# A change to a kernel

A Trainium2 kernel in raw Bass. Each change is traced through the code before it is run; then its result is given, and at the end why.

## The inputs

From the reference program:

~~~python
D_MODEL = 1024
BATCH = 1
SEQ = 1024
DEPTH = 2
DEC_BATCH = 8
DEC_SEQ = 8
PAST_LEN = 2048
PAGE_SIZE = 128
HEAD_DIM = 64
N_HEADS_A = 8
N_KV_A = 2
N_HEADS_B = 8
N_KV_B = 8
N_ATTN_HEADS = N_HEADS_A + N_HEADS_B
WINDOW_A = 128
DILATED_BRANCHES = ((128, 1), (512, 4), (2048, 16))
WINDOW_B = 2048
BLK = 128
POOL_WINDOWS = (2, 4, 8, 16)
N_POOL_GROUPS = 4
POOL_GROUP = D_MODEL // N_POOL_GROUPS
POOL_CTX = 15
D_FF = 4 * D_MODEL
N_ATTN_LAYERS = (DEPTH + 1) // 2
N_POOL_LAYERS = DEPTH // 2
RMS_EPS = 1e-6
NEG = -1e30
Q_A = N_HEADS_A * HEAD_DIM
Q_B = N_HEADS_B * HEAD_DIM
KV_A_W = N_KV_A * HEAD_DIM
KV_B_W = N_KV_B * HEAD_DIM
D_IN = Q_A + Q_B + 2 * KV_A_W + 2 * KV_B_W
D_MIX = Q_A + Q_B
kernel_name = "hybrid_swa_sink_dilated_pool_decoder_step"
_drawn_inputs = setup_inputs
def setup_inputs(seed: int = 0) -> dict:
    key = jax.random.key(seed)
    ks = jax.random.split(key, 16)
    nrm = jax.random.normal
    f32 = jnp.float32
    buf_a = min(WINDOW_A, PAST_LEN)
    buf_b = min(WINDOW_B, PAST_LEN)
    return {
        'x_prompt': nrm(ks[0], (BATCH, SEQ, D_MODEL), f32),
        'x_sample': nrm(ks[1], (DEC_BATCH, DEC_SEQ, D_MODEL), f32),
        'cache_a_k': nrm(ks[2], (N_ATTN_LAYERS, DEC_BATCH, buf_a, N_KV_A, HEAD_DIM), f32),
        'cache_a_v': nrm(ks[3], (N_ATTN_LAYERS, DEC_BATCH, buf_a, N_KV_A, HEAD_DIM), f32),
        'cache_b_k': nrm(ks[4], (N_ATTN_LAYERS, DEC_BATCH, buf_b, N_KV_B, HEAD_DIM), f32),
        'cache_b_v': nrm(ks[5], (N_ATTN_LAYERS, DEC_BATCH, buf_b, N_KV_B, HEAD_DIM), f32),
        'state_pool': nrm(ks[6], (N_POOL_LAYERS, DEC_BATCH, POOL_CTX, D_MODEL), f32),
        'norm_g': 1.0 + 0.05 * nrm(ks[7], (DEPTH, 4, D_MODEL), f32),
        'attn_w_in': nrm(ks[8], (N_ATTN_LAYERS, D_MODEL, D_IN), f32) * D_MODEL ** -0.5,
        'attn_w_out': nrm(ks[9], (N_ATTN_LAYERS, D_MIX, D_MODEL), f32) * D_MIX ** -0.5,
        'attn_sinks': 0.5 * nrm(ks[10], (N_ATTN_LAYERS, N_HEADS_A), f32),
        'pool_w': nrm(ks[11], (N_POOL_LAYERS, N_POOL_GROUPS, POOL_GROUP, POOL_GROUP), f32) * POOL_GROUP ** -0.5,
        'pool_scale': 1.0 + 0.1 * nrm(ks[12], (N_POOL_LAYERS, D_MODEL), f32),
        'mlp_w1': nrm(ks[13], (DEPTH, D_MODEL, D_FF), f32) * D_MODEL ** -0.5,
        'mlp_w2': nrm(ks[14], (DEPTH, D_FF, D_MODEL), f32) * D_FF ** -0.5,
    }
def setup_inputs(seed=0):
    import zlib
    import numpy as np
    out = dict(_drawn_inputs(seed))
    spreads = {}
    factors = {}
    for name, (base, spread) in spreads.items():
        noise = np.random.default_rng([zlib.crc32(name.encode()), seed]).standard_normal(out[name].shape)
        drawn = base * np.exp(spread * noise) if base else spread * noise
        out[name] = __import__('jax').numpy.asarray(drawn.astype(out[name].dtype))
    for name, factor in factors.items():
        out[name] = (out[name] * factor).astype(out[name].dtype)
    return out
~~~

## The kernel

This version passes the check below. Parts that the changes do not touch are left out, as marked.

~~~python
from contextlib import ExitStack
from dataclasses import dataclass, field
import numpy as np
import concourse.bass as bass
from concourse import mybir
F32 = mybir.dt.float32
F32R = mybir.dt.float32r
BF16 = mybir.dt.bfloat16
ALU = mybir.AluOpType
ACT = mybir.ActivationFunctionType
AX = mybir.AxisListType
P = 128
D = 1024
KT = D // P
SEQ = 1024
NB = 8
NQ = 8
NS = NB * NQ
TOK = SEQ + NS
PT = SEQ // P
NT = PT + 1
TOKEN_CHUNKS = ((0, 384), (384, 384), (768, 320))
HD = 64
NH = 8
# ... lines 25 to 27 left out
FFB = 4
# ... lines 29 to 49 left out
def shape_constants():
# ... lines 51 to 56 left out
    for t in range(CT):
        pair, second = divmod(t, 2)
# ... lines 59 to 101 left out
class Core:
    def __init__(self, nc, ctx):
        self.nc, self.ctx = nc, ctx
        self.stage_sems = []
        self.ps = ctx.enter_context(nc.psum_tensor("ps", [P, 8, 512], F32))
# ... lines 107 to 109 left out
        self.both = self.sb("both", [P, NS])
        self.base = nc.sbuf_base
        self.next_stat = 0
    def sb(self, name, shape, dt=F32, ctx=None, side=None):
        return (ctx or self.ctx).enter_context(self.nc.sbuf_tensor(name, shape, dt, side=side))
    def at(self, name, offset, shape, dt=F32):
        return self.nc.alloc_sbuf_tensor_at(name, shape, dt, offset=offset)
    def sem(self, name):
        self.stage_sems.append(self.nc.alloc_semaphore(name=name))
# ... lines 119 to 127 left out
    def banks(self, first, n, width=512):
        return self.ps[:, first:first + n, :].rearrange("p a b -> p (a b)")[:, 0:n * 512 if width == 512 else width]
# ... lines 130 to 165 left out
class Turned:
    def __init__(self, core, tag, xn, ps, xT_hi, xT_lo):
        self.xn, self.ps, self.xT_hi, self.xT_lo = xn, ps, xT_hi, xT_lo
        self.turned = core.sem(tag + "turned")
        self.hi_done = core.sem(tag + "hi_done")
        self.lo_done = core.sem(tag + "lo_done")
    def wait_slot(self, dve, t):
        if t >= 2:
            dve.wait_ge(self.turned, t - 1)
    def turn(self, core, pe, pre, t):
        pe.wait_ge(pre.normed, t + 1)
        n = len(self.ps)
        if t >= n:
            pe.wait_ge(self.lo_done, t - n + 1)
# ... lines 180 to 182 left out
        last.then_inc(self.turned, 1)
    def take_hi(self, nc, act, t):
        act.wait_ge(self.turned, t + 1)
        c, new = new_columns(t)
        nc.scalar.activation(self.xT_hi[:, :, c], self.ps[t % len(self.ps)][:, :, new], ACT.Copy).then_inc(self.hi_done, 1)
    def take_lo(self, nc, dve, t):
        dve.wait_ge(self.hi_done, t + 1)
        c, new = new_columns(t)
        nc.vector.tensor_tensor(self.xT_lo[:, :, c], self.ps[t % len(self.ps)][:, :, new],
                                self.xT_hi[:, :, c].bitcast(F32), ALU.subtract).then_inc(self.lo_done, 1)
# ... lines 193 to 200 left out
class Attend:
    KEYS = In.XT_HI
    BIAS_HIGH = KEYS + CT * 2048
    PT = BIAS_HIGH + 3 * 4096
# ... lines 205 to 209 left out
    LEAST = In.K_ROWS
# ... lines 211 to 213 left out
class Sample:
# ... lines 215 to 219 left out
    KT = VA + 1024
# ... lines 221 to 228 left out
    PT = PA + 4 * P * 4
    PT_A = PT + (CT + 1) * P * 4
    SMALL = PT_A + 2 * NS * 4
# ... lines 232 to 247 left out
def in_project(core, identity, x_src, gain, w_in, xT_hi, xT_lo, qT, kaT, kbT, v, outs):
    nc = core.nc
    W = 256
    chunks = [4, 5, 6, 7, 8, 0, 1, 2, 3]
# ... lines 252 to 265 left out
    hi_done = core.sem("in_hi_done")
    lo_done = core.sem("in_lo_done")
# ... lines 268 to 296 left out
    def sync(sp):
        def load_x(t):
            if t >= xs:
                sp.wait_ge(pre.normed, t - xs + 1)
            for rows, src in token_rows(*x_src, t):
                sp.dma_start(x[rows, t % xs, :], src).then_inc(x_in[t % xs], 16)
        load_x(0)
        sp.dma_start(pre.gain, gain.partition_broadcast(P)).then_inc(pre.gain_in, 16)
        for n, c in enumerate(chunks):
# ... lines 306 to 311 left out
            if n >= 2:
                sp.wait_ge(lo_done, n - 1)
# ... lines 314 to 320 left out
            for j in range(2):
                for half in range(2):
                    src = half * W + (2 * c + j) * HD
                    dst = (2 * j + half) * HD
                    sp.dma_start(raw[:, n % 2, :, dst:dst + HD],
                                 w_rows[:, :, src:src + HD]).then_inc(raw_in[n % 2], 16)
# ... lines 327 to 330 left out
    def scalar(act, leading_parts):
        def split(n):
# ... lines 333 to 337 left out
            nc.scalar.activation(w_hi[:, n % 2], raw[:, n % 2], ACT.Copy).then_inc(hi_done, 1)
# ... lines 339 to 352 left out
        nc.scalar.activation(w_hi[:, 0, REST], raw[:, 0, REST], ACT.Copy).then_inc(hi_done, 1)
        tn.take_hi(nc, act, 0)
        square(1)
        for n in range(NKV):
# ... lines 357 to 380 left out
            if n + 2 < len(chunks):
# ... lines 382 to 388 left out
        for m in range(KT):
            act.wait_ge(q_ready, m + 1)
            for j, (c, w) in enumerate(TOKEN_CHUNKS):
# ... lines 392 to 394 left out
            if m % 2 == 1 and n < len(chunks):
# ... lines 396 to 403 left out
    def vector(dve):
        def lo(n):
            dve.wait_ge(hi_done, n + 1)
            nc.vector.tensor_tensor(w_lo[:, n % 2], raw[:, n % 2], w_hi[:, n % 2].bitcast(F32),
                                    ALU.subtract).then_inc(lo_done, 1)
# ... lines 409 to 415 left out
        nc.vector.tensor_tensor(w_lo[:, 0, FIRST], raw[:, 0, FIRST], w_hi[:, 0, FIRST].bitcast(F32),
                                ALU.subtract).then_inc(lo_first, 1)
        dve.wait_ge(hi_done, 1)
        nc.vector.tensor_tensor(w_lo[:, 0, REST], raw[:, 0, REST], w_hi[:, 0, REST].bitcast(F32),
                                ALU.subtract).then_inc(lo_done, 1)
# ... lines 421 to 424 left out
        def take_keys(i):
            n, t = divmod(i, NT)
# ... lines 427 to 435 left out
        for i in range(NT):
# ... lines 437 to 440 left out
            if i == 4:
                lo(1)
# ... lines 443 to 445 left out
        for n in range(NK):
# ... lines 447 to 449 left out
            lo(n + 2)
        for n in range(NK + 2, len(chunks)):
            lo(n)
    def tensor(pe):
# ... lines 454 to 465 left out
        for n in range(NKV):
            pe.wait_ge(lo_done, n + 1)
            for t in range(NT):
                i = n * NT + t
                if n == 0:
                    pe.wait_ge(tn.lo_done, t + 1)
# ... lines 472 to 474 left out
                for k in range(KT):
                    for a, b in ((xT_hi, w_hi), (xT_hi, w_lo), (xT_lo, w_hi)):
                        last = nc.tensor.matmul(core.ps[:, 6 + i % 2, 0:W], a[:, k, c:c + P], b[:, n % 2, k, :],
                                                start=(k == 0 and b is w_hi and a is xT_hi),
                                                stop=(k == KT - 1 and a is xT_lo))
# ... lines 480 to 484 left out
        for m in range(KT):
            n = NKV + m // 2
            pe.wait_ge(lo_done, n + 1)
# ... lines 488 to 491 left out
            for k in range(KT):
                for a, b in ((w_hi, xT_hi), (w_hi, xT_lo), (w_lo, xT_hi)):
                    lhs = a[:, n % 2, k, (m % 2) * P:(m % 2 + 1) * P]
                    for j, (c, w) in enumerate(TOKEN_CHUNKS):
                        last = nc.tensor.matmul(core.ps[:, 3 * (m % 2) + j, 0:w], lhs, b[:, k, c:c + w],
                                                start=(k == 0 and a is w_hi and b is xT_hi),
                                                stop=(k == KT - 1 and a is w_lo))
            last.then_inc(q_ready, 1)
    return InProject(sync, gpsimd, scalar, vector, tensor, lo_done, kv_taken, NKV * NT, q_ready, q_taken)
class Keys:
# ... lines 502 to 509 left out
    def pair(self, x):
        return self.tiles[:, 2 * x:2 * x + 2, :]
    def load(self, sp, b, x):
        sp.dma_start(self.pair(x).rearrange("p e c -> p (e c)"), cache_pair(self.cache["b_k"], b, x)).then_inc(
# ... lines 514 to 535 left out
def prompt_attention(core, inp, qT, qT_offset, kaT, kbT, v, prompt_bias, sinks, load_sample, q_b, q_a):
    nc = core.nc
    SB = 7
    LAG = 5
    WA, WB = 2 * P, SEQ
    HEADS = 2 * NH
# ... lines 542 to 546 left out
    neg_sink = core.at("pa_neg_sink", base + Attend.SINK + 32, [P, NH])
    k_hi = core.at("pa_k_hi", base + Attend.K_HI, [P, 1 + NH // 2, SEQ], F32R)
    k_lo = core.at("pa_k_lo", base, [P, 1 + NH // 2, TOK], F32R)
    q_hi = core.at("pa_q_hi", base + Attend.Q_HI, [P, KT, P], F32R)
    q_lo = core.at("pa_q_lo", qT_offset, [P, KT, TOK], F32R)
    probs = core.at("pa_probs", base + Attend.PROBS, [P, SB, SEQ])
    pT = core.at("pa_pT", base + Attend.PT, [P, 4, 4 * P])
    least = core.at("pa_least", base + Attend.LEAST, [P, PT, HEADS])
    den = core.at("pa_den", base + Attend.LEAST + 512, [P, PT, HEADS])
    rden = core.at("pa_rden", base + Attend.LEAST + 1024, [P, NH * HD])
    spread = core.at("pa_spread", base + Attend.SPREAD, [P, 2, 4 * P])
    sink_in = core.sem("pa_sink_in")
    tables_in = [core.sem(f"pa_tables_in{x}") for x in range(3)]
    sink_ready = core.sem("pa_sink_ready")
    hi_done = core.sem("pa_hi_done")
    lo_done = core.sem("pa_lo_done")
    scored = core.sem("pa_scored")
    biased = core.sem("pa_biased")
    exped = core.sem("pa_exped")
    rden_ready = core.sem("pa_rden_ready")
    spread_ready = core.sem("pa_spread_ready")
    turned = core.sem("pa_turned")
    copied = [core.sem("pa_copied_act"), core.sem("pa_copied_dve")]
# ... lines 570 to 588 stand in the diff
    spread_index = [n for n in range(len(groups)) if is_spread(n)]
    def before(n):
        return sum(not is_spread(m) for m in range(n))
    of_pair = {}
    for n, (u, _, _) in enumerate(groups):
        of_pair.setdefault(u, []).append(n)
    def groups_at(step):
        u = step - LAG
        mine = of_pair.get(u - u % 2, [])
        cut = (len(mine) + 1) // 2
        return mine[cut:] if u % 2 else mine[:cut]
    STEPS = U + LAG
    step_of = {n: step for step in range(STEPS) for n in groups_at(step)}
    def batches_at(step):
        return [range(n, min(n + 2, len(groups))) for n in range(0, len(groups), 2)
                if step_of[min(n + 1, len(groups) - 1)] == step]
# ... lines 605 to 656 stand in the diff
        sp.dma_start(bias_a[:].rearrange("p h c -> p (h c)"), prompt_bias[:, 0:NH * WA]).then_inc(tables_in[0], 16)
        table_b = prompt_bias[:, NH * WA:].rearrange("p (h c) -> p h c", h=NH)
        sp.wait_ge(inp.q_ready, KT)
        for x, c in ((1, slice(WB - 2 * P, WB)), (2, slice(0, WB - 2 * P))):
            sp.dma_start(bias_low[:, :, c], table_b[:, 0:5, c]).then_inc(tables_in[x], 16)
# ... lines 662 to 674 stand in the diff
    def high_piece(n):
# ... lines 676 to 683 stand in the diff
                wait_for_scores(act, n)
                high_piece(n)
        def copy(n):
# ... lines 687 to 693 stand in the diff
                return
            m = before(n)
            if m >= 4:
                act.wait_ge(multiplied, m - 3)
# ... lines 698 to 704 stand in the diff
                    copy(n)
            if step < U:
                u = step
                i, j, half = parts_of(u)
                w = n_tiles(u) * P
                act.wait_ge(biased, u + 1)
                d = 2 * j + half
                row = probs[:, u % SB, 0:w + (j < 4)]
                nc.scalar.activation(row, row, ACT.Exp, bias=least[:, i, d:d + 1], scale=-1.0,
                                     accum_out=den[:, i, d:d + 1]).then_inc(exped, 1)
            high_parts(step)
    def vector(dve):
        def take_outputs(u):
# ... lines 718 to 726 stand in the diff
        dve.wait_ge(sink_in, 16)
        nc.vector.tensor_scalar(neg_sink[:], sink_b[:], -1.0, None, ALU.mult).then_inc(sink_ready, 1)
        dve.wait_ge(sink_ready, 1)
        dve.wait_ge(tables_in[0], 16)
        for step in range(STEPS + 1):
            if step < U:
                u = step
                i, j, half = parts_of(u)
                h = head(j, half)
                d = 2 * j + half
                w = n_tiles(u) * P
                dve.wait_ge(scored, u + 1)
                if u >= SB:
                    dve.wait_ge(turned, turned_after(u - SB))
                if j < 4:
# ... lines 742 to 757 stand in the diff
            for n in (n for batch in batches_at(step) for n in batch):
                if copier[n] == 1:
                    dve.wait_ge(turned, n + 1)
                    m = before(n)
                    if m >= 4:
                        dve.wait_ge(multiplied, m - 3)
                    k = groups[n][2]
# ... lines 765 to 778 stand in the diff
            kv = max(0, j - 3)
            if u == 0:
                pe.wait_ge(inp.q_taken, KT - 1)
            if u == 2:
                pe.wait_ge(inp.q_taken, KT)
# ... lines 784 to 793 stand in the diff
                        if q is q_lo and kc + w == n_tiles(u) * P:
                            mm.then_inc(scored, 1)
        def turn(n):
            u, g, k = groups[n]
# ... lines 798 to 804 stand in the diff
                last.then_inc(turned, 1)
                return
            if g == 0:
                pe.wait_ge(exped, u + 2)
            for half in range(2):
                for t in range(k):
                    c = (half * k + t) * P
                    last = nc.tensor.transpose(core.ps[:, 4 + n % 2, c:c + P],
                                               probs[:, (u + half) % SB, (g + t) * P:(g + t + 1) * P],
                                               core.identity[:])
            last.then_inc(turned, 1)
        def multiply(n):
            u, g, k = groups[n]
            i, j, _ = parts_of(u)
            if is_spread(n):
                return
            if g == 0 and j % 4 == 0 and i > 0:
                pe.wait_ge(o_taken, 2 * i - 1 + j // 4)
            wait_for_copy(n)
            for t in range(k):
                kt = first_tile(u) + g + t
                for half in range(2):
                    vc = half * HD if j < 4 else P + (2 * (j - 4) + half) * HD
                    c = (half * k + t) * P
                    last = nc.tensor.matmul(core.ps[half * HD:(half + 1) * HD, 6 + j // 4,
                                                    j % 4 * P:(j % 4 + 1) * P],
                                            v[:, kt, vc:vc + HD], pT[:, before(n) % 4, c:c + P],
                                            start=(g + t == 0), stop=(g + t == n_tiles(u) - 1))
            last.then_inc(multiplied, 1)
        for step in range(STEPS):
            if step < U and step % 2 == 0:
                scores(step)
            for batch in batches_at(step):
                for n in batch:
                    turn(n)
                if batch[0] >= 2:
                    multiply(batch[0] - 2)
                    multiply(batch[0] - 1)
        for n in range((len(groups) - 1) // 2 * 2, len(groups)):
            multiply(n)
    return PromptAttention(sync, gpsimd, scalar, vector, tensor, leading_parts)
@dataclass
class SampleAttention:
# ... lines 848 to 854 left out
    scored: object
    multiplied: object
    o_turned: object
    o_taken: object
def sample_attention(core, qT, kaT, kbT, v, q_b, q_a, cache, sinks, bias_b, bias_a, keys):
# ... lines 860 to 862 left out
    W = CT * P
    OWN = W + P
    RING = (0, 1, 2, 7)
    at = lambda name, offset, shape: core.at("sa_" + name, core.base + offset, shape)
# ... lines 867 to 881 left out
    den = at("den", Sample.SMALL + 192, [P, NB, 5])
    den_sum = at("den_sum", Sample.SMALL + 352, [P, NB, 2])
    rden = at("rden", Sample.SMALL + 416, [P, NB, 2])
# ... lines 885 to 893 left out
    scored = core.sem("sa_scored")
# ... lines 895 to 897 left out
    exped = core.sem("sa_exped")
    den_ready = core.sem("sa_den_ready")
    rden_ready = core.sem("sa_rden_ready")
# ... lines 901 to 904 left out
    o_taken = core.sem("sa_o_taken")
# ... lines 906 to 908 left out
    for b in range(NB + 1):
        if b < NB:
            order += [("key", b, t) for t in range(KG)]
        if b >= 1:
            order += [("prob", b - 1, g) for g in range(len(PG))]
    at = {x: n for n, x in enumerate(order)}
    KEY_COPIERS = (1, 1, 0, 1, 0, 1, 0, 1, 0, 1, 0)
    copier = [KEY_COPIERS[x] if kind == "key" else x % 2 for kind, _, x in order]
    def bank(n):
        return RING[n % len(RING)]
    def copied_by(n):
        return copied[copier[n]], copier[:n + 1].count(copier[n])
    def copy_entry(copy, n):
        kind, b, x = order[n]
        if kind == "key" and x < CT:
            return copy(kT[:, x], core.ps[:, bank(n), :].rearrange("p (c k) -> p c k", c=PAIRS))
        if kind == "key":
            return copy(kT_a[:], core.ps[:, bank(n), 0:P])
        first, count = PG[x]
        if first is None:
# ... lines 929 to 931 left out
    def wait_for_entry(eng, n):
        kind, b, x = order[n]
        if kind == "key":
            eng.wait_ge(keys_turned, KG * b + x + 1)
            if b >= 1:
                eng.wait_ge(scored, b)
        else:
            eng.wait_ge(probs_turned, len(PG) * b + x + 1)
            if b >= 1:
                eng.wait_ge(multiplied, b)
    score_b = core.banks(4, 3)
    score_a = core.banks(4, 3)[0:HQ, W + NQ:W + NQ + P + NQ]
# ... lines 944 to 975 left out
    def scalar(act):
        def copies(kind, b, count):
            for x in range(count):
                n = at[kind, b, x]
                if copier[n] == 0:
                    wait_for_entry(act, n)
                    copy_entry(lambda out, in_: nc.scalar.activation(out, in_, ACT.Copy), n).then_inc(copied[0], 1)
        def exps(b):
            act.wait_ge(negated, b + 1)
            own = slice(W + P - NS + b * NQ, W + P - NS + (b + 1) * NQ)
            own_a = slice(own.start - W + P, own.stop - W + P)
            x = b % 2
            nb, na = neg_m[:, b, 0:1], neg_m[0:HQ, b, 1:2]
            nc.scalar.activation(pb[:, x, 0:W], pb[:, x, 0:W], ACT.Exp, bias=nb, accum_out=den[:, b, 0:1])
            nc.scalar.activation(pb[:, x, own], pb[:, x, own], ACT.Exp, bias=nb, accum_out=den[:, b, 2:3])
            nc.scalar.activation(pa[:, x, 0:P], pa[:, x, 0:P], ACT.Exp, bias=na, accum_out=den[0:HQ, b, 1:2])
            nc.scalar.activation(pa[:, x, own_a], pa[:, x, own_a], ACT.Exp, bias=na, accum_out=den[0:HQ, b, 3:4])
            nc.scalar.activation(den[0:HQ, b, 4:5], sink[:], ACT.Exp, bias=na).then_inc(exped, 1)
        for half in range(2):
            rows = slice(half * HD, (half + 1) * HD)
            for j in range(PAIRS):
                nc.scalar.activation(q_b[rows, :, j, half * NQ:(half + 1) * NQ],
                                     qT[rows, PAIRS + j, SEQ:TOK].rearrange("p (b i) -> p b i", b=NB),
                                     ACT.Copy).then_inc(q_b_ready, 1)
        for b in range(NB + 1):
            if b >= 1:
                exps(b - 1)
            if b < NB:
                copies("key", b, KG)
            if b >= 1:
                copies("prob", b - 1, len(PG))
    def vector(dve):
        def copies(kind, b, count):
            for x in range(count):
                n = at[kind, b, x]
                if copier[n] == 1:
                    wait_for_entry(dve, n)
                    copy_entry(nc.vector.tensor_copy, n).then_inc(copied[1], 1)
        def softmax(b):
# ... lines 1015 to 1017 left out
            dve.wait_ge(scored, b + 1)
# ... lines 1019 to 1033 left out
        def normaliser(b):
            dve.wait_ge(exped, b + 1)
            nc.vector.tensor_tensor(den_sum[:, b], den[:, b, 0:2], den[:, b, 2:4], ALU.add).then_inc(den_ready, 1)
# ... lines 1037 to 1040 left out
            nc.vector.reciprocal(rden[:, b], den_sum[:, b]).then_inc(rden_ready, 1)
        def o_copy(b):
            dve.wait_ge(multiplied, b + 1)
            dve.wait_ge(rden_ready, b + 1)
# ... lines 1045 to 1049 left out
        def o_take(b):
# ... lines 1051 to 1058 left out
            last.then_inc(o_taken, 1)
        for tile in (m, den, m_cache):
            nc.vector.memset(tile[:], 1.0).then_inc(cleared, 1)
        for half in range(2):
# ... lines 1063 to 1086 left out
    def tensor(pe):
# ... lines 1088 to 1104 left out
        def score(b):
# ... lines 1106 to 1123 left out
            nc.tensor.matmul(score_a[:, P:P + NQ], q_a[:, b, :], kaT[:, own], start=True,
                             stop=True).then_inc(scored, 1)
        def turn_probs(b):
            pe.wait_ge(exped, b + 1)
# ... lines 1128 to 1139 left out
        def multiply(b):
            pe.wait_ge(v_in[b % 2], 16 * (CT // 2 + 1) * (b // 2 + 1))
            if b >= 1:
                pe.wait_ge(o_taken, b)
# ... lines 1144 to 1170 left out
DOWN_TILES = [PT] + list(range(PT))
PLACES = [0, PT] + list(range(1, PT))
# ... lines 1173 to 1184 left out
        nc.scalar.activation((self.junk if junk is None else junk)[rows], x, ACT.Square, scale=1.0 / 32,
                             accum_out=self.ms[rows, q:q + 1]).then_inc(self.squared, 1)
# ... lines 1187 to 1195 left out
class Residual:
# ... lines 1197 to 1201 left out
    def load(self, sp, src, q):
        for rows, piece in token_rows(*src, PLACES[q]):
            sp.dma_start(self.x(q)[rows, :], piece).then_inc(self.x_in[q % len(self.slots)], 16)
    def wait_loaded(self, eng, q):
        n = len(self.slots)
        pieces = sum(1 + (PLACES[u] == PT) for u in range(q % n, q + 1, n))
        eng.wait_ge(self.x_in[q % n], 16 * pieces)
class Mlp:
    PARTS = 2 * NT
    def __init__(self, core, tag, w1, w2, sb, xT_hi, xT_lo):
        self.core, self.nc = core, core.nc
# ... lines 1213 to 1216 left out
        self.hi_done = core.sem(tag + "hi_done")
        self.lo_done = core.sem(tag + "lo_done")
# ... lines 1219 to 1238 left out
    def load(self, sp, b, n, ahead=0, first=False):
        if n in (3, 4, 5, 6):
            src = self.w2[bass.ds((b + ahead) * (FFB * P) + (n - 3) * P, P), :]
        else:
            src = self.w1_rows[:, :, bass.ds((b + ahead) * (FFB * P) + (3 if n == 7 else n) * P, P)]
        if not first:
            sp.wait_ge(self.lo_done, b * 8 + (8 * ahead + n - 1))
        sp.dma_start(self.raw_view(n), src).then_inc(self.raw_in[n % 2], 16)
# ... lines 1247 to 1253 left out
    def split_hi(self, act, b, n, ahead=0, first=False):
# ... lines 1255 to 1261 left out
        self.nc.scalar.activation(self.split_into(n)[0], self.raw_view(n), ACT.Copy).then_inc(self.hi_done, 1)
# ... lines 1263 to 1293 left out
    def split_lo(self, dve, b, n, ahead=0):
        dve.wait_ge(self.hi_done, b * 8 + (8 * ahead + n + 1))
        hi, lo = self.split_into(n)
        self.nc.vector.tensor_tensor(lo, self.raw_view(n), hi.bitcast(F32), ALU.subtract).then_inc(self.lo_done, 1)
# ... lines 1298 to 1331 left out
    def wait_tile_added(self, eng, tile):
        eng.wait_ge(self.part_added, (NBLK - 1) * self.PARTS + 2 * (DOWN_TILES.index(tile) + 1))
    def take_sample(self, dve):
        dve.wait_ge(self.summed, 1)
        self.nc.vector.tensor_copy(self.sb.y[P - NS:P, PT, :], self.core.banks(4, 2)[P - NS:P, :]).then_inc(
            self.sample_taken, 1)
    def wait_whole(self, eng, q):
        if PLACES[q] == PT:
            eng.wait_ge(self.sample_taken, 1)
        else:
            self.wait_tile_added(eng, PLACES[q])
# ... lines 1343 to 1348 left out
    def up(self, pe, b, i, ahead=0, first=False):
        pe.wait_ge(self.lo_done, b * 8 + (8 * ahead + (8 if i == 3 else i + 1)))
        if not first:
            pe.wait_ge(self.relu_done, b * 12 + (3 * (4 * ahead + i) - 3))
        for k in range(KT):
            for x, (a, b_) in enumerate(self.passes(i)):
                for j in range(len(TOKEN_CHUNKS)):
                    out, c = self.up_columns(i, j)
                    mm = self.nc.tensor.matmul(out, a[:, k, :], b_[:, k, c], start=(k == 0 and x == 0),
                                               stop=(k == KT - 1 and x == 2))
        mm.then_inc(self.up_ready, 1)
    def up_chunk(self, j, tiles=range(KT)):
        out, c = self.up_columns(0, j)
        for k in tiles:
            for x, (a, b_) in enumerate(self.passes(0)):
                mm = self.nc.tensor.matmul(out, a[:, k, :], b_[:, k, c], start=(k == 0 and x == 0),
                                           stop=(k == KT - 1 and x == 2))
        return mm
    def down_part(self, n, tiles=range(FFB)):
        t, half = DOWN_TILES[n // 2], n % 2
        sb = self.sb
        passes = [(sb.h_hi, sb.w2_hi), (sb.h_hi, sb.w2_lo), (sb.h_lo, sb.w2_hi)][0:2 if t == PT else 3]
        for k in tiles:
            for x, (a, w) in enumerate(passes):
                mm = self.nc.tensor.matmul(self.core.ps[:, 6 + half, :], a[:, k, t * P:t * P + P],
                                           w[:, k, half * 512:(half + 1) * 512],
                                           start=(k == 0 and x == 0), stop=(k == FFB - 1 and x == len(passes) - 1))
        if FFB - 1 in tiles:
            mm.then_inc(self.part_ready, 1)
    def down(self, pe, b, first=False):
        pe.wait_ge(self.lo_done, b * 8 + 7)
# ... lines 1380 to 1384 left out
    def last_down(self, pe, between):
        b = NBLK - 1
        pe.wait_ge(self.lo_done, b * 8 + 7)
# ... lines 1388 to 1401 left out
    def sum_sample(self, pe):
        pe.wait_ge(self.part_added, (NBLK - 1) * self.PARTS + 2)
        for half in range(2):
            mm = self.nc.tensor.matmul(self.core.ps[P - NS:P, 4 + half, :], self.core.both[:],
                                       self.sb.y[:, PT, half * 512:(half + 1) * 512], start=True, stop=True)
        mm.then_inc(self.summed, 1)
# ... lines 1408 to 1433 left out
def trunk(core, sample, qT, qT_offset, xT_hi, xT_lo, ins, gains, tables, x_in, x1, x3, outs):
# ... lines 1435 to 1459 left out
    before = core.at("t_before", XT_HI + 8 * KB, [NB * CTX, D])
# ... lines 1461 to 1529 left out
    turned = core.sem("m1_turned")
# ... lines 1531 to 1539 left out
        return core.feature_banks(6 if q in (5, 7) else 0 if q in (1, 3) else 2)
# ... lines 1541 to 1543 left out
    def columns(q):
        t = PLACES[q]
        return slice(t * P, t * P + (P if t < PT else NS))
# ... lines 1547 to 1549 left out
        return sum(len(out_columns(u)) for u in range(q))
# ... lines 1551 to 1572 left out
    with nc.Block() as block:
        @block.sync
        def _(sp):
            def load_w_out(i):
                for part, src in w_out_pieces(i):
                    sp.dma_start(wo_raw[part, wo_slot(i), :], src).then_inc(wo_in[i], 16)
            def load_x(j):
# ... lines 1580 to 1582 left out
                for r, piece in stored_rows(*x_in, OUT_TILES[j]):
                    sp.dma_start(out_x(j)[r, :], piece).then_inc(out_x_in[j % 2], 16)
            def store_x1(j):
                sp.wait_ge(x1_added, j + 1)
                for r, piece in stored_rows(*x1, OUT_TILES[j]):
                    sp.dma_start(piece, out_x(j)[r, :]).then_inc(x1_stored[j % 2], 16)
# ... lines 1589 to 1610 left out
            sp.wait_ge(m0.lo_done, NBLK * 8)
# ... lines 1612 to 1644 left out
            for q in range(NT):
                sp.wait_ge(x3_added, q + 1)
                for r, piece in stored_rows(*x3, PLACES[q]):
                    sp.dma_start(piece, y[r, PLACES[q], :]).then_inc(x3_stored, 16)
# ... lines 1649 to 1653 left out
            sp.wait_ge(m1.lo_done, NBLK * 8)
# ... lines 1655 to 1658 left out
            for q in range(NT):
                for x, c in enumerate(out_columns(q)):
                    sp.wait_ge(out_added, out_pieces(q) + x + 1)
                    for r, piece in stored_rows(outs["y_prompt"], outs["y_sample"], PLACES[q]):
                        sp.dma_start(piece[:, c], y[r, PLACES[q], c]).then_inc(out_stored, 16)
# ... lines 1664 to 1668 left out
        def _(pool):
# ... lines 1670 to 1704 left out
        def _(act):
# ... lines 1706 to 1723 left out
            def take_hi(q):
                act.wait_ge(turned, q + 1)
                c, new = new_columns(PLACES[q])
                nc.scalar.activation(xT_hi[:, :, c], turned_ps(q)[:, :, new], ACT.Copy).then_inc(xT_hi_done, 1)
            def split_o(j):
                if o_slot(j) is None:
                    act.wait_ge(sample.o_taken, NB)
# ... lines 1731 to 1735 left out
            def split_w_out(i):
                act.wait_ge(wo_in[i], 16 * len(w_out_pieces(i)))
                if i == 0:
                    act.wait_ge(sample.scored, NB)
# ... lines 1740 to 1837 left out
            act.wait_ge(turned, NT)
# ... lines 1839 to 1843 left out
        def _(dve):
# ... lines 1845 to 1907 left out
            def next_input(q):
                r = rows_of(q)
                if q >= 3:
                    dve.wait_ge(turned, q - 2)
                pre1.scale(nc, dve, y[r, PLACES[q], :], xn[r, q % 3, :], q, r)
            def take_lo(q):
                dve.wait_ge(xT_hi_done, q + 1)
                c, new = new_columns(PLACES[q])
                nc.vector.tensor_tensor(xT_lo[:, :, c], turned_ps(q)[:, :, new], xT_hi[:, :, c].bitcast(F32),
                                        ALU.subtract).then_inc(xT_lo_done, 1)
# ... lines 1918 to 1943 left out
            def split_w_out(i):
                dve.wait_ge(wo_hi_done, i + 1)
                nc.vector.tensor_tensor(wo_lo[:, wo_slot(i), :], wo_raw[:, wo_slot(i), :], wo_hi[:, i, :].bitcast(F32),
                                        ALU.subtract).then_inc(wo_lo_done, 1)
# ... lines 1948 to 1960 left out
            def take_out_lo(j):
                dve.wait_ge(out_hi_done, j + 1)
                c, new = new_columns(OUT_TILES[j])
                nc.vector.tensor_tensor(xT_lo[:, :, c], turn_ps[:, :, new], xT_hi[:, :, c].bitcast(F32),
                                        ALU.subtract).then_inc(out_lo_done, 1)
# ... lines 1966 to 2069 left out
        def _(pe):
# ... lines 2071 to 2110 left out
            def turn(q):
# ... lines 2112 to 2119 left out
                op.then_inc(turned, 1)
# ... lines 2121 to 2125 left out
            def multiply(j, i):
# ... lines 2127 to 2129 left out
                else:
                    hi, lo = o_hi[:, o_slot(j), k, :], o_lo[:, k, o_columns(j)]
# ... lines 2132 to 2172 left out
            pe.wait_ge(m0.lo_done, 1)
# ... lines 2174 to 2198 left out
            pe.wait_ge(m1.lo_done, 1)
# ... lines 2200 to 2213 left out
def build(nc, ins, tables, outs, scratch):
# ... lines 2215 to 2218 left out
    with ExitStack() as ctx:
        core = Core(nc, ctx)
        with ExitStack() as attention:
# ... lines 2222 to 2239 left out
            with nc.Block() as block:
                @block.sync
                def _(sp):
# ... lines 2243 to 2245 left out
                def _(pool):
# ... lines 2247 to 2249 left out
                def _(act):
# ... lines 2251 to 2253 left out
                def _(dve):
# ... lines 2255 to 2257 left out
                def _(pe):
# ... lines 2259 to 2279 left out
    for name, shape in shapes.items():
# ... lines 2281 to 2294 left out
    for name, (shape, _) in results.items():
# ... lines 2296 to 2301 left out
~~~

## The check

Each version is built for the chip and then run in the instruction-level simulator with its race detector on. The run must end, and the outputs must be finite and agree with the reference within bounds. A version can fail by a data race, a semaphore race, a deadlock, NaN or inf, wrong values, a read of memory that it has not written, or a refusal by the build. The simulator fills memory that was never written with NaN and refuses most reads of bytes that still belong to an earlier tile.

## Change 1, to the kernel above

~~~diff
--- before.py
+++ after.py
@@ -570,19 +570,31 @@
     multiplied = core.sem("pa_multiplied")
     o_taken = core.sem("pa_o_taken")
     U = PT * HEADS
+    AHEAD = 2
+    def window_pairs(i, js):
+        return [(i, j) for j in js] if i < PT else []
+    sequence = [pair for i in range(AHEAD) for pair in window_pairs(i, range(4))] + window_pairs(AHEAD, (0, 1))
+    for i in range(PT):
+        partners = window_pairs(i + AHEAD, (2, 3)) + window_pairs(i + AHEAD + 1, (0, 1)) + [None] * 4
+        for j in range(4):
+            sequence.append((i, 4 + j))
+            if partners[j] is not None:
+                sequence.append(partners[j])
+    place = {pair: p for p, pair in enumerate(sequence)}
+    closing = [2 * p + 1 for p, (_, j) in enumerate(sequence) if j % 4 == 3]
     def parts_of(u):
-        return u // HEADS, u % HEADS // 2, u % 2
+        return *sequence[u // 2], u % 2
     def head(j, half):
         return j + 4 * half if j < 4 else 2 * (j - 4) + half
     def first_tile(u):
         i, j, _ = parts_of(u)
         return 0 if j >= 4 else max(0, i - 1)
     def n_tiles(u):
-        return u // HEADS + 1 - first_tile(u)
+        return parts_of(u)[0] + 1 - first_tile(u)
     groups = []
     for u in range(0, U, 2):
         groups += [(u, g, min(2, n_tiles(u) - g)) for g in range(0, n_tiles(u), 2)]
-        if u % NH == NH - 2:
+        if u + 1 in closing:
             groups.append((u, 0, 0))
     def is_spread(n):
         return groups[n][2] == 0
@@ -605,52 +617,65 @@
     def turned_after(u):
         return of_pair[u - u % 2][-1] + 1
     def score_chunks(u):
+        i, j, half = parts_of(u)
         w = n_tiles(u) * P
-        left = w if w <= 512 else 384 if w <= 768 else 512
-        chunks = [(512 - left, 0, left)]
+        if u < 2:
+            return [(half * 512, 0, w)]
+        if j < 4:
+            windows = sum(pair[1] < 4 for pair in sequence[:u // 2])
+            low = u // 2 < place[4, 4] and windows % 2 == 1
+            return [(half * 1024 + 512 + (0 if low else 256), 0, w)]
+        left = w if w <= 512 else 384 if w <= 640 else 512
+        chunks = [(half * 1024 + 512 - left, 0, left)]
         if w > left:
-            chunks.append((512, left, w - left))
+            chunks.append((half * 1024 + 512, left, w - left))
         return chunks
-    def wide(u):
-        return n_tiles(u) * P > 512
-    def score_banks(u):
-        return core.banks(2 * (u % 2), 2) if wide(u) else core.banks(2 * (u // 2 % 2) + u % 2, 1)
     def score_ps(u):
         c, _, _ = score_chunks(u)[0]
-        return score_banks(u)[:, c:c + n_tiles(u) * P]
+        return core.banks(0, 4)[:, c:c + n_tiles(u) * P]
+    def columns(u):
+        return {c // P for head in (u, u + 1) for c0, _, w in score_chunks(head) for c in range(c0, c0 + w, P)}
     def biased_before(u):
-        if wide(u):
-            return u
-        return u - 1 if u >= 2 and wide(u - 2) else u - 2
-    copier = [int(n % 2 == 1 and u % HEADS >= NH and k > 0) for n, (u, _, k) in enumerate(groups)]
+        return max([m + 2 for m in range(0, u, 2) if columns(m) & columns(u)], default=0)
+    copier = [int(n % 2 == 1 and parts_of(u)[1] >= 4 and k > 0) for n, (u, _, k) in enumerate(groups)]
+    rounds = {u: x for x, u in enumerate(closing)}
+    def group_of(n):
+        return rounds[groups[n][0] + 1]
     def wait_for_copy(n):
         if is_spread(n):
-            nc.tensor.wait_ge(spread_ready, groups[n][0] // NH + 1)
+            nc.tensor.wait_ge(spread_ready, group_of(n) + 1)
         else:
             mine = [copier[m] for m in range(n + 1) if not is_spread(m)]
             nc.tensor.wait_ge(copied[copier[n]], mine.count(copier[n]))
+    pieces = []
+    for i in range(PT):
+        first_used = min(place[i, 0], place[i, 4])
+        pieces.append((max(-1, first_used - 5), i, None))
+        for j in range(0, KT, 2):
+            free = place[i - 1, j + 1] + 1 if i > 0 else -1
+            pieces.append((max(free, place[i, j] - 4), i, j))
+    pieces.sort(key=lambda piece: piece[0])
+    piece_no = {(i, j): n for n, (_, i, j) in enumerate(pieces)}
+    assert all(p < (place[i, j] if j is not None else place[i, 0]) for p, i, j in pieces)
+    LEADING = 3
+    assert [j for _, _, j in pieces[:LEADING]] == [None, 0, 2]
     def split_pieces(step):
-        i, at = step // HEADS, step % HEADS
-        if step < 0:
-            return [0, 1, 2]
-        if at == NH + 1 and i + 1 < PT:
-            return [3 * (i + 1), 3 * (i + 1) + 1]
-        return [3 * i + 2] if at == 1 and 0 < i < PT else []
+        return [n for n, (p, _, _) in enumerate(pieces) if n >= LEADING and max(p, 0) * 2 + 1 == step]
     def piece_views(n):
-        i, kind = divmod(n, 3)
+        _, i, j = pieces[n]
         c = slice(i * P, (i + 1) * P)
-        if kind == 0:
+        if j is None:
             return [(kaT[:, c], k_hi[:, 0, c], k_lo[:, 0, c]), (kbT[:, :, c], k_hi[:, 1:, c], k_lo[:, 1:, c])]
-        pairs = slice(4 * (kind - 1), 4 * kind)
+        pairs = slice(j, j + 2)
         return [(qT[:, pairs, c], q_hi[:, pairs, :], q_lo[:, pairs, c])]
     def table_of(h):
         return bias_low[:, h, :] if h < 5 else bias_high[:, h - 5, :]
     def lo_pieces(n):
-        return sum(1 + (m % 3 == 0) for m in range(n))
+        return sum(1 + (j is None) for _, _, j in pieces[:n])
     def wait_for_scores(eng, n):
-        i, kind = divmod(n, 3)
-        if kind > 0 and i > 0:
-            eng.wait_ge(scored, HEADS * (i - 1) + NH * kind)
+        _, i, j = pieces[n]
+        if j is not None and i > 0:
+            eng.wait_ge(scored, 2 * place[i - 1, j + 1] + 2)
     def sync(sp):
         sp.dma_start(sink_b[:], sinks.partition_broadcast(P)).then_inc(sink_in, 16)
         sp.wait_ge(inp.lo_done, 8)
@@ -662,13 +687,12 @@
             sp.dma_start(bias_high[:, :, c], table_b[:, 5:NH, c]).then_inc(tables_in[x], 16)
         load_sample(sp)
     def gpsimd(pool):
-        for step in range(-1, U):
-            for n in split_pieces(step):
-                pool.wait_ge(hi_done, lo_pieces(n + 1))
-                for x, (src, hi, lo) in enumerate(piece_views(n)):
-                    if lo_pieces(n) + x > 0:
-                        pool.wait_ge(lo_done, lo_pieces(n) + x)
-                    nc.gpsimd.tensor_tensor(lo, src, hi.bitcast(F32), ALU.subtract).then_inc(lo_done, 1)
+        for n in range(len(pieces)):
+            pool.wait_ge(hi_done, lo_pieces(n + 1))
+            for x, (src, hi, lo) in enumerate(piece_views(n)):
+                if lo_pieces(n) + x > 0:
+                    pool.wait_ge(lo_done, lo_pieces(n) + x)
+                nc.gpsimd.tensor_tensor(lo, src, hi.bitcast(F32), ALU.subtract).then_inc(lo_done, 1)
         pool.wait_ge(turned, len(groups))
         nc.gpsimd.memset(q_b[:], 0.0)
         nc.gpsimd.memset(q_a[:], 0.0)
@@ -676,8 +700,8 @@
         for x, hi, lo in piece_views(n):
             nc.scalar.activation(hi, x, ACT.Copy).then_inc(hi_done, 1)
     def leading_parts():
-        high_piece(0)
-        high_piece(1)
+        for n in range(LEADING):
+            high_piece(n)
     def scalar(act):
         def high_parts(step):
             for n in split_pieces(step):
@@ -687,7 +711,7 @@
             u, _, k = groups[n]
             act.wait_ge(turned, n + 1)
             if is_spread(n):
-                x = u // NH
+                x = group_of(n)
                 if x >= 2:
                     act.wait_ge(o_taken, x - 1)
                 nc.scalar.activation(spread[:, x % 2, :], core.ps[:, 4 + n % 2, :], ACT.Copy).then_inc(spread_ready, 1)
@@ -698,7 +722,6 @@
             nc.scalar.activation(pT[:, m % 4, 0:2 * k * P], core.ps[:, 4 + n % 2, 0:2 * k * P],
                                  ACT.Copy).then_inc(copied[0], 1)
         act.wait_ge(inp.q_taken, KT)
-        high_piece(2)
         for step in range(STEPS):
             for n in (n for batch in batches_at(step) for n in batch):
                 if copier[n] == 0:
@@ -718,9 +741,9 @@
             i, j, _ = parts_of(u)
             group = j // 4
             dve.wait_ge(multiplied, before(turned_after(u)))
-            x = u // NH
+            x = rounds[u]
             dve.wait_ge(spread_ready, x + 1)
-            dve.wait_ge(lo_done, lo_pieces(3 * i + 2 + group))
+            dve.wait_ge(lo_done, lo_pieces(piece_no[i, j - 1] + 1))
             nc.vector.tensor_tensor(qT[:, 4 * group:4 * group + 4, i * P:(i + 1) * P],
                                     core.ps[:, 6 + group, :].rearrange("p (j c) -> p j c", j=4),
                                     spread[:, x % 2, :].rearrange("p (j c) -> p j c", j=4), ALU.mult).then_inc(o_taken, 1)
@@ -742,16 +765,18 @@
                     table, start = bias_a[:, h, WA - w:], neg_sink[:, h:h + 1]
                     nc.vector.tensor_copy(probs[:, u % SB, w:w + 1], start)
                 else:
-                    if i in (0, 2) and d == NH:
+                    if i in (0, AHEAD) and d == NH:
                         dve.wait_ge(tables_in[1 + i // 2], 32)
                     table, start = table_of(h)[:, WB - w:], -NEG
                 nc.vector.tensor_tensor_reduce(probs[:, u % SB, 0:w], score_ps(u), table, -0.125, start,
                                                ALU.add, ALU.min, least[:, i, d:d + 1]).then_inc(biased, 1)
-            if 1 <= step <= U and step % NH == 0:
-                i, d = divmod(step - NH, HEADS)
-                dve.wait_ge(exped, step)
-                if step > NH:
-                    dve.wait_ge(turned, spread_index[step // NH - 2] + 1)
+            if step - 2 in closing:
+                x = rounds[step - 2]
+                i, j, _ = parts_of(step - 2)
+                d = 2 * j + 2 - NH
+                dve.wait_ge(exped, step - 1)
+                if x >= 1:
+                    dve.wait_ge(turned, spread_index[x - 1] + 1)
                 nc.vector.reciprocal(rden[:].rearrange("p (h d) -> p h d", h=NH),
                                      den[:, i, d:d + NH].rearrange("p (h o) -> p h o", o=1).to_broadcast([P, NH, HD])
                                      ).then_inc(rden_ready, 1)
@@ -765,14 +790,14 @@
                     nc.vector.tensor_copy(pT[:, m % 4, 0:2 * k * P],
                                           core.ps[:, 4 + n % 2, 0:2 * k * P]).then_inc(copied[1], 1)
             u = step - LAG - 3
-            if u >= 0 and u % NH == NH - 1:
+            if u in closing:
                 take_outputs(u)
         take_outputs(U - 1)
     def tensor(pe):
         def scores(u):
             i, j, _ = parts_of(u)
-            if u % NH == 0:
-                pe.wait_ge(lo_done, lo_pieces(3 * i + 2 + u // NH % 2))
+            if j % 2 == 0:
+                pe.wait_ge(lo_done, lo_pieces(max(piece_no[i, None], piece_no[i, j]) + 1))
             if biased_before(u) > 0:
                 pe.wait_ge(biased, biased_before(u))
             k0 = first_tile(u) * P
@@ -784,10 +809,11 @@
                 pe.wait_ge(inp.kv_taken, inp.kv_tiles)
             own = slice(i * P, (i + 1) * P)
             for q, k in ((q_hi, k_hi), (q_hi, k_lo), (q_lo, k_hi)):
-                for c, kc, w in score_chunks(u):
+                for (c, kc, w), (c_odd, _, _) in zip(score_chunks(u), score_chunks(u + 1)):
                     for half in range(2):
                         rows = slice(half * HD, (half + 1) * HD)
-                        mm = nc.tensor.matmul(score_banks(u + half)[:, c:c + w],
+                        at = c_odd if half else c
+                        mm = nc.tensor.matmul(core.banks(0, 4)[:, at:at + w],
                                               q[rows, j, own] if q is q_lo else q[rows, j, :],
                                               k[rows, kv, k0 + kc:k0 + kc + w],
                                               start=(q is q_hi and k is k_hi), stop=(q is q_lo))
@@ -798,7 +824,7 @@
             if n >= 2:
                 wait_for_copy(n - 2)
             if is_spread(n):
-                pe.wait_ge(rden_ready, u // NH + 1)
+                pe.wait_ge(rden_ready, group_of(n) + 1)
                 for p in range(4):
                     last = nc.tensor.transpose(core.ps[:, 4 + n % 2, p * P:(p + 1) * P], rden[:, p * P:(p + 1) * P],
                                                core.identity[:])
~~~

### Trace

1. The diff, hunk by hunk:
   - It adds `AHEAD`, `sequence`, `place` and `closing`, so pairs of heads run in a new order. `parts_of` and `n_tiles` follow `sequence`, and spread groups follow `closing`.
   - `score_chunks` and `score_ps` place scores in banks 0 to 3 by column. `biased_before` compares 128-wide columns, and `copier` and `rounds` are re-derived.
   - Splitting of q and k becomes the `pieces` list. `wait_for_scores`, `lo_pieces` and `piece_views` follow it.
   - `gpsimd` walks all pieces, and `leading_parts` takes three of them.
   - The spread index `x` becomes `group_of(n)` or `rounds[u]`.
   - The reciprocal's trigger becomes `step - 2 in closing`, and the `take_outputs` trigger becomes `u in closing`.
   - `scores` waits by piece and the matmul takes separate even and odd columns. `turn` waits `rden_ready` by `group_of(n)`.

2. The sequence by hand. Positions 0 to 3 are (0,0) to (0,3), 4 to 7 are (1,0) to (1,3), and 8 and 9 are (2,0) and (2,1). Then come 10 (0,4), 11 (2,2), 12 (0,5), 13 (2,3), 14 (0,6), 15 (3,0), 16 (0,7), 17 (3,1), 18 (1,4), 19 (3,2). Tile 5 occupies 50 (5,4), 51 (7,2), 52 (5,5), 53 (7,3), 54 (5,6), 55 (5,7). Tile 6 has 56 to 59 and tile 7 has 60 to 63. That is 64 pairs, equal to `U // 2`, and each pair appears once.

3. Does a piece come too late, or fail the assertions? Tile 0 gives -1 for `None`, 0 and 2. Tile 1's `None` also gives -1, but the sort is stable and it stands fourth, so the first three are `[None, 0, 2]`. Samples: (1,0) at max(2, 0) = 2 < 4; (1,2) at 4 < 6; (2,0) at 6 < 8; (2,2) at 8 < 11; (6,6) at place[5,7] + 1 = 56 < 58; (7,4) at 58 < 60. Both assertions hold on these. ACT emits the piece at step 2p+1, after the Exp for that step, and PE needs it at step 2·place or later, so the piece is not behind its user.

4. Is q_hi overwritten while scores still read it? `wait_for_scores` waits `scored >= 2 * place[i - 1, j + 1] + 2`. For (1,0) that is 2·1 + 2 = 4, both heads of (0,1). `scored` rises per head in sequence order, so the rewrite of pairs 0 and 1 follows their last reader. This closes.

5. Score columns. Pair 0 takes columns 0 to 127 and 512 to 639. Pair 1 has `windows` = 1, hence low: 512 and 1536, width 128. It overlaps pair 0's column 4, so `biased >= 2`. Pair 2 is high: 768 and 1792, with no overlap with pair 1 and no wait on it. So PE may write bank 1 at 768 while DVE reads bank 1 at 512, two engines in one bank. The Trainium skill's PSUM page says a bank and quadrant, not an address, is the unit of collision. The bytes are disjoint and each byte reuse is ordered by `biased >= m + 2`. Whether the check's detector works by byte or by bank is not printed, so this stays a possible fault, dependent on timing.

6. Normaliser triggers. `closing` begins 7 (0,3), 15 (1,3), 27 (2,3), 33 (0,7), 43 (3,3), 49 (1,7). So the rounds are 0 tile 0 window, 1 tile 1 window, 2 tile 2 window, 3 tile 0 wide, 4 tile 3 window, 5 tile 1 wide. In the reciprocal, j = 3 gives d = 0 and j = 7 gives d = 8, the right halves of `den`. The wait `exped >= step - 1` is u + 1, all heads through the closing one. This closes.

7. `take_outputs` runs at step u + 8 for u in `closing`, with the loop ending at step 133, so u = 127 falls only to the final call. There is one increment of `o_taken` per round, in round order: tile 0 window makes it 1, tile 1 window 2, tile 2 window 3.

8. Who waits on `o_taken`? In `copy`, `act.wait_ge(o_taken, x - 1)` uses rounds and is consistent. In `multiply`, which the diff does not touch, stand `if g == 0 and j % 4 == 0 and i > 0:` and `pe.wait_ge(o_taken, 2 * i - 1 + j // 4)`. Those numbers belong to the old alternation of window and wide rounds. Do they still name rounds that are already finished?

9. Pair (1,0): the wait is 2·1 - 1 + 0 = 1, met by round 0. Pair (2,0), at position 8, u = 16: the wait is 2·2 - 1 = 3. Bank 6 is free once round 1 is taken, which is count 2, but count 3 comes only from round 2, whose closing head is u = 27, tile 2's own window.

10. Can round 2 be taken first? `take_outputs(27)` does `dve.wait_ge(multiplied, before(turned_after(27)))`, which counts every non-spread group up to u = 26, including the group of (2,0) and the later groups of (2,1), (2,2) and (2,3). Each `multiplied` increment sits on PE's last matmul of `multiply`. PE is stopped at the wait in front of the first of these, and its queue holds the later ones behind that wait. No other printed line raises `pa_o_taken`. The cycle is PE waiting for `o_taken` 3, which only DVE's `take_outputs(27)` can give, and that call needing `multiplied` from that same PE multiply.

11. Could another path reach 3? Round 3, tile 0 wide, comes later in DVE's program order and also needs later multiplies. The count stays at 2. The cycle needs no particular timing and is met on every schedule.

12. Remaining places. `spread[:, x % 2]` is reused after `o_taken >= x - 1`, which is round x - 2 taken, and this closes. The table wait `i in (0, AHEAD)` with d == 8 gives `tables_in[1]` and `tables_in[2]`; widths for tiles 0 and 1 reach at most 256 columns, inside the first table slice. This closes as well.

13. Weighing. The stale `o_taken` threshold blocks PE for ever at tile 2's first window multiply, with certainty. The shared-bank access of step 5 can come earlier but depends on timing and on how the detector counts. The forecast is a run that stops with PE and DVE waiting on each other.

Verdict before the run: it deadlocks (chance of passing: 3 in 100).

### Result

The version failed with a data race.

~~~text
PsumBankConflict: PSUM bank conflict (core 0): DVE READ(ps) and the earlier PE WRITE(ps) both use PSUM bank 1, partitions 0-31, and nothing orders them: the earlier instruction is PE instruction #1790 and engine DVE is only synchronized with PE instructions through #1784.
Prior Instruction I-3947 :  PE Matmult out=[dt.float32@ps_set+768:[[4096, 128], [1, 128]]] in=[dt.float32r@pa_k_hi_70_set:[[5120, 64], [1, 128]], dt.float32r@pa_q_lo_73_set+2176:[[8704, 64], [1, 128]]] start_tensor_calc=False stop_tensor_calc=True tile_size=(64, 128) tile_position=(0, 0)  update:S[pa_scored]++1
Current Instruction I-1345 : DVE TENSOR_TENSOR_REDUCE_ADD_MIN out=[dt.float32@pa_probs_74_set+2048:[[7168, 128], [1, 128]], dt.float32@pa_least_76_set+2:[[128, 128], [1, 1]]] in=[dt.float32@ps_set+512:[[4096, 128], [1, 128]], dt.float32@pa_bias_a_65_set+384:[[2048, 128], [1, 128]], dt.float32@pa_neg_sink_69_set+1:[[8, 128], [1, 1]], -0.125] isa_opcode=174 verify=True op_name=TENSOR_TENSOR_REDUCE_ADD_MIN rd1_en=True subdim=0 shape=CustomDveShape.TTSS imm2=0.0 row=1 perf_max=0 stateful=False 
~~~

## Trying a fix

Step 5 found it: PE #1790 writes `ps` at 768, pair 2; DVE, synchronized through #1784, reads 512, pair 1, both bank 1. Ordering must go by bank. Step 9's stale `o_taken` threshold needs round numbers, and `take_outputs` one step earlier, or tile 7's wide round locks.

~~~diff
--- before.py
+++ after.py
@@ -623,7 +623,6 @@
             return [(half * 512, 0, w)]
         if j < 4:
-            windows = sum(pair[1] < 4 for pair in sequence[:u // 2])
-            low = u // 2 < place[4, 4] and windows % 2 == 1
-            return [(half * 1024 + 512 + (0 if low else 256), 0, w)]
+            early = u // 2 < place[0, 4] and u // 2 % 2 == 0
+            return [(half * 1024 + (0 if early else 768), 0, w)]
         left = w if w <= 512 else 384 if w <= 640 else 512
         chunks = [(half * 1024 + 512 - left, 0, left)]
@@ -634,8 +633,8 @@
         c, _, _ = score_chunks(u)[0]
         return core.banks(0, 4)[:, c:c + n_tiles(u) * P]
-    def columns(u):
-        return {c // P for head in (u, u + 1) for c0, _, w in score_chunks(head) for c in range(c0, c0 + w, P)}
+    def banks_of(u):
+        return {c // 512 for head in (u, u + 1) for c0, _, w in score_chunks(head) for c in range(c0, c0 + w, P)}
     def biased_before(u):
-        return max([m + 2 for m in range(0, u, 2) if columns(m) & columns(u)], default=0)
+        return max([m + 2 for m in range(0, u, 2) if banks_of(m) & banks_of(u)], default=0)
     copier = [int(n % 2 == 1 and parts_of(u)[1] >= 4 and k > 0) for n, (u, _, k) in enumerate(groups)]
     rounds = {u: x for x, u in enumerate(closing)}
@@ -790,5 +789,5 @@
                     nc.vector.tensor_copy(pT[:, m % 4, 0:2 * k * P],
                                           core.ps[:, 4 + n % 2, 0:2 * k * P]).then_inc(copied[1], 1)
-            u = step - LAG - 3
+            u = step - LAG - 2
             if u in closing:
                 take_outputs(u)
@@ -846,5 +845,5 @@
                 return
             if g == 0 and j % 4 == 0 and i > 0:
-                pe.wait_ge(o_taken, 2 * i - 1 + j // 4)
+                pe.wait_ge(o_taken, rounds[2 * place[i - 1, j + 3] + 1] + 1)
             wait_for_copy(n)
             for t in range(k):
~~~

Every score write now follows the last DVE read in its banks, and each output bank waits for its own previous round. With the old lag, group 111 would block PE before group 114 is turned, which head 127 needs before `take_outputs(119)`; the shorter lag puts that call at step 126. Waits on PE batches stay at most one odd step ahead. Left-out buffer overlaps remain the main risk; a pass is likely. Chance of passing: 80 in 100.

The patched version passed the check.

The pass confirms the patch as a whole; it was not run on a chip. Bank-wise waits cure the conflict, and `AHEAD` and `sequence` stay. They give up the overlap where pairs share a bank: window pairs beside wide pairs above 512 columns now take turns with them. The `o_taken` threshold and the shorter lag were not tested alone, so the predicted lock at tile 7 rests on the recount.

## Why change 1 failed

The deciding rule is in the message and in the Trainium skill's PSUM page: two engines collide by bank and quadrant, not by address. Before the change, narrow pairs took banks 0 and 1 or 2 and 3 in turn, and pairs above 512 columns waited for all earlier reads. A chip is exposed too: that page measures a TensorE write against a VectorE read as status 1004 with wrong data when the streams overlap.

The trace in hindsight. Step 5 had the pair, the addresses and the skill rule, then set the rule aside: "Whether the check's detector works by byte or by bank is not printed". The rule that it had just cited names the unit, so an unordered pair that breaks it should have counted as a fault. Step 13 ranked it below the deadlock as dependent on timing, although no wait orders pair 2's write against pair 1's read, and it comes at place 2, before the deadlock's place 8.

The deadlock of steps 8 to 11 recounts correctly: (2,0) asks for 3 where only rounds 0 and 1 can be taken. It was not run, because the conflict stopped the version first. The patched version asks for 2. The same old formula also errs the other way: for (7,4) it asks for 14, while tile 6's wide round is the fifteenth taken.

To carry over. When a change lets two of PE, ACT and DVE use one PSUM bank, compare their accesses, reads and writes alike, by bank and quadrant, not by address, and rank an unordered pair by where it first occurs.
